# Two-layer modulated transformer with grouped-query and windowed attention and feed-forward

A Trainium2 kernel in Tile, and a series of changes to it. Each change is traced through the code, then its result is given.

The kernel runs two transformer layers over 512 grid tokens and 256 context tokens, holding activations as tiles of 128 partitions and splitting fp32 operands into a rounded F32R part and a remainder. `start` forms the modulation columns and the first normalised input, while generators such as `gqa_k` load weights, project with the TensorE and evacuate PSUM through the ScalarE and VectorE. In `mixing`, `attend` issues attention items on the TensorE in a fixed order, and `Flow` slots the remaining projections between them while `flow.live` keeps the count of tag `s` within 45 slots. Tiles of a tag share a fixed number of slots, taken at the first write and given back after the last access. Dependencies tracked per tile order the engines and DMAs.

## The inputs

The reference program's inputs, by name, type and shape:

~~~text
x: float32 [1, 512, 1024]
c: float32 [1, 1024]
ctx: float32 [1, 256, 1024]
c_ctx: float32 [1024]
w_mod: float32 [2, 1024, 6144]
b_mod: float32 [2, 6144]
norm1: float32 [2, 1024]
w_in: float32 [2, 1024, 4352]
na_rpb: float32 [2, 8, 15, 31]
q_gain: float32 [2, 64]
k_gain: float32 [2, 64]
w_pa: float32 [2, 512, 1024]
w_pb: float32 [2, 512, 1024]
w_o: float32 [2, 1024, 1024]
norm2: float32 [2, 1024]
w_ffn_in: float32 [2, 1024, 5632]
w_ffn_out: float32 [2, 2816, 1024]
final_norm: float32 [1024]
~~~

## The kernel

This version passes the check below. Parts that the changes do not touch are left out, as marked.

~~~python
from collections import deque
import numpy as np
import concourse.bass as bass
import concourse.bacc as bacc
import concourse.tile as tile
from concourse import mybir
from concourse.bass_utils import run_bass_kernel_spmd
F32 = mybir.dt.float32
F32R = mybir.dt.float32r
AF = mybir.ActivationFunctionType
ALU = mybir.AluOpType
AX = mybir.AxisListType
PSUM = bass.MemoryType.PSUM
DRAM = bass.MemoryType.DRAM
P = 128
D = 1024
KB = D // P
S = 512
CTX = 256
T = S + CTX
DEPTH = 2
HD = 64
GRID_W, GRID_H = 64, 8
WIN_W = 16
FF = 2816
FB = FF // P
CHUNKS = ((0, 6), (6, 6), (12, 6), (18, 4))
EPS = 1e-6
QSCALE = -(HD ** -0.5)
BIG = 3.0e38
COLS = dict(nq=(0, 4), nk=(512, 4), gq=(1536, 4), gk=(2048, 1), gv=(2176, 1), ga=(2304, 8), gb=(3328, 8))
ORDER = ("gk", "gv", "gq", "nk", "nq", "ga", "gb")
BLOCK = {}
# ... lines 34 to 37 left out
COL = 0.216 / 512
PASS = 0.109
SLOTS = 45
ATT_P, ATT_PT = 3, 8
RESERVE = 8.0
HEAD = 4
SHIFTS = (6, 7)
EARLY = 0.95
def drain(steps):
    while True:
        try:
            next(steps)
        except StopIteration as e:
            return e.value
class Until:
    def __init__(self, t, all=False):
        self.t, self.all = t, all
class Filler:
    def __init__(self, steps, cost, slots, keep=0):
        self.steps, self.cost, self.slots, self.keep = steps, cost, slots, keep
        self.state = 0
        self.wake = 0.0
class Flow:
    def __init__(self, fillers, live, pace):
        self.clock = 0.0
        self.held = 0.0
        self.fillers = fillers
        self.live = live
        self.pace = pace
        self.spent = 0.0
        self.cur = None
    def until(self, latency, all=False):
        return Until(self.clock + latency, all)
    def fits(self, f):
        return self.live + f.slots + f.keep <= SLOTS
# ... lines 73 to 120 left out
    def rest(self, t):
        times = [f.wake for f in self.fillers if f.state == 2] + [self.held]
        self.clock = min([v for v in times if v > self.clock] + [t])
# ... lines 124 to 142 left out
    def force(self, ready):
        while not ready():
            if not self.fill():
                self.rest(self.clock + 0.5)
class Item:
    def __init__(self, scores, turns, values, free, ready, cost, done=None):
        self.scores, self.turns, self.values, self.done = scores, turns, values, done
        self.free, self.ready, self.cost = free, ready, cost
        self.at = 0.0
class Trunk:
    def __init__(self, tc, nc, dram):
        self.tc, self.nc, self.d = tc, nc, dram
        self.uid = 0
    def name(self, s):
        self.uid += 1
        return f"{s}{self.uid}"
    def slot(self, n, dt=F32, cols=T):
        return self.spool.tile([P, cols], dt, tag="s", name=self.name(n))
    def ps(self, tag, n="ps", cols=512):
        if tag not in self.pbufs:
            tag = "t" if "t" in self.pbufs else "a"
        return self.psum.tile([P, cols], F32, tag=tag, bufs=self.pbufs[tag], name=self.name(n))
    def raw(self, src, cols=D, pool=None):
        t = (pool or self.wpool).tile([P, cols], F32, tag="wr", name=self.name("wr"))
        if len(src.shape) == 3:
            self.nc.sync.dma_start(t[:].rearrange("p (j c) -> p j c", j=src.shape[0]), src.rearrange("j p c -> p j c"))
        else:
            self.nc.sync.dma_start(t, src)
        return t
    def weight(self, src, cols, eng=None):
        nc = self.nc
        raw = self.raw(src, cols)
        hi = self.wpool.tile([P, cols], F32R, tag="wh", name=self.name("wh"))
        nc.scalar.activation(hi, raw, AF.Copy)
        lo = self.wpool.tile([P, cols], F32R, tag="wl", name=self.name("wl"))
        (eng or nc.gpsimd).tensor_tensor(lo, raw, hi[:].bitcast(F32), op=ALU.subtract)
        return hi, lo
    def steps(self, ps, w, rhs, a, b, nk=KB, first=0):
        nc = self.nc
        whi, wlo = w
# ... lines 183 to 191 left out
    def gemm(self, *args):
        drain(self.steps(*args))
    def halves(self, src, n, tag="s"):
        nc = self.nc
        hi, lo = self.slot("hi", F32R), self.slot("lo", F32R)
# ... lines 197 to 199 left out
    def constants(self, pool):
        nc, d = self.nc, self.d
        def load(n, shape):
            t = pool.tile(shape, F32, name=n + "_sb")
            nc.sync.dma_start(t, d[n])
            return t
        self.ccol = load("ccol", [P, KB * 2])
        self.ident = load("ident", [P, P])
        self.silu(self.ccol, pool.tile([P, KB * 2], F32, name="silu_t"))
# ... lines 209 to 211 left out
        self.cos, self.sin = [pool.tile([P, S], F32, name=n) for n in ("cos_sb", "sin_sb")]
        self.ones = pool.tile([P, 1], F32, name="ones")
        nc.vector.memset(self.ones, 1.0 / D)
        self.hones = pool.tile([P, 2], F32, name="hones")
# ... lines 216 to 218 left out
        self.expo = pool.tile([P, 16], F32, name="expo")
        nc.vector.memset(self.expo, -0.5)
        self.qgain = pool.tile([P, DEPTH], F32, name="qgain")
        nc.vector.tensor_scalar(self.qgain, self.gain[:, 0:DEPTH], QSCALE, None, op0=ALU.mult)
        self.mod = [pool.tile([P, 2, 48], F32, name=f"mod{l}") for l in range(DEPTH)]
        self.A = [[pool.tile([P, 2, KB], F32, name=f"A{l}_{i}") for i in range(2)] for l in range(DEPTH)]
        self.G = [[pool.tile([P, 2, KB], F32, name=f"G{l}_{i}") for i in range(2)] for l in range(DEPTH)]
    def conditions(self, pool):
        crow = pool.tile([P, 2, D], F32, name=self.name("crow"))
        junk = pool.tile([P, D], F32, name=self.name("junk"))
# ... lines 229 to 237 left out
    def mod_one(self, l, n, crow, junk):
# ... lines 239 to 243 left out
        nc.vector.tensor_tensor_reduce(
            w, w, crow[:, 0], 1.0, 0.0, ALU.mult, ALU.add, self.mod[l][:, 0, n : n + 1])
    def mod_bias(self, l, lo, up):
        for s in range(2 if l == 0 or up <= 16 else 1):
            m = self.mod[l][:, s, lo:up]
            self.nc.vector.tensor_tensor(m, m, self.bmod[:, l, lo:up], op=ALU.add)
    def derive(self, l, i):
        nc = self.nc
        for s in range(2 if l == 0 or i == 0 else 1):
            o = 24 * i
            nc.vector.scalar_tensor_tensor(
                self.A[l][i][:, s], self.mod[l][:, s, o + 8 : o + 16], 1.0, self.norms[:, 2 * l + i],
                op0=ALU.add, op1=ALU.mult)
# ... lines 257 to 261 left out
    def square(self, x, a, b, pool, acc):
        nc = self.nc
        n = b - a
        if acc is None:
            acc = pool.tile([P, S], F32, tag="acc", name=self.name("acc"))
            nc.scalar.activation(acc[:, :n], x[:, a:b], AF.Square)
            return acc
        sq = pool.tile([P, S], F32, tag="sq", name=self.name("sq"))
# ... lines 270 to 272 left out
    def rstd(self, acc, n, pool):
        nc = self.nc
        st = self.ps("a", "st")
        nb = n // P
        for t in range(nb):
            nc.tensor.matmul(st[:, t : t + 1], acc[:, t * P : (t + 1) * P], self.ones, start=True, stop=True)
        return self.spread(st, nb, pool)
    def spread(self, st, nb, pool):
        nc = self.nc
        r = pool.tile([P, 4], F32, tag="rs", name=self.name("rs"))
# ... lines 283 to 293 left out
    def modulate(self, l, i, k, x, rb, a, b, h, pool):
        nc = self.nc
        s = int(a >= S)
        if len(h[0]) == k:
            h[0].append(self.slot("h", F32R))
            h[1].append(self.slot("hl", F32R))
        hi, lo = h[0][k], h[1][k]
        u = pool.tile([P, S], F32, tag="u", name=self.name("u"))[:, : b - a]
        g = self.A[l][i][:, s, k : k + 1]
        sh = self.mod[l][:, s, 24 * i + k : 24 * i + k + 1]
        nc.vector.scalar_tensor_tensor(u, x[k][:, a:b], g, rb[:, : b - a], op0=ALU.mult, op1=ALU.mult)
        nc.scalar.activation(hi[:, a:b], u, AF.Identity, bias=sh)
        nc.vector.scalar_tensor_tensor(
            lo[:, a:b], u, sh, hi[:, a:b].bitcast(F32), op0=ALU.add, op1=ALU.subtract)
    def start(self, h, pool, others):
        nc, d = self.nc, self.d
        mod = self.mod[0]
        crow = [pool.tile([P, D], F32, tag="row", name=self.name("crow")) for _ in range(2)]
        junk = [pool.tile([P, D], F32, tag="row", name=self.name("junk")) for _ in range(2)]
        for s in range(2):
            for half in range(2):
                cp = self.ps("a", "cp")
                for j in range(4):
                    c = 2 * (4 * half + j) + s
                    nc.tensor.matmul(
                        cp[:, j * P : (j + 1) * P], self.ccol[:, c : c + 1].to_broadcast([P, P]), self.ident,
                        start=True, stop=True)
                nc.scalar.activation(crow[s][:, half * 512 : half * 512 + 512], cp, AF.Copy)
        mp = self.ps("a", "mp")
        def product(k, w, c):
            for j in range(KB):
                nc.tensor.matmul(
                    mp[:, c : c + 2], w[:, j * P : (j + 1) * P], self.ccol[:, 2 * j : 2 * j + 2],
                    start=(j == 0), stop=(j == KB - 1), skip_group_check=True)
            for s in range(2):
                nc.vector.tensor_tensor(
                    mod[:, s, k : k + 1], mp[:, c + s : c + s + 1], self.bmod[:, 0, k : k + 1], op=ALU.add)
        def scale(k):
            w = self.raw(d["wmodT"][k], pool=pool)
            for s in range(2):
                nc.vector.tensor_tensor_reduce(
                    junk[0], w, crow[s], 1.0, 0.0, ALU.mult, ALU.add, mod[:, s, k : k + 1])
        for k in (8, 9):
            scale(k)
        head = [lambda i=i: product(16 - HEAD + i, self.raw(d["wmod0"][i], pool=pool), 2 * i) for i in range(HEAD)]
        for step in head:
            step()
        x, acc = [], []
        for k in range(KB):
            x.append(self.slot("x"))
            nc.sync.dma_start(x[k], d["x"][k])
        for k in range(KB):
            sq = pool.tile([P, T], F32, tag="qt", name=self.name("sq"))
            nc.scalar.activation(sq, x[k], AF.Square)
            if k % 4 == 0:
                acc.append(sq)
            else:
                eng = nc.gpsimd if k < 4 else nc.vector
                eng.tensor_tensor(acc[-1], acc[-1], sq, op=ALU.add)
        nc.vector.tensor_tensor(acc[1], acc[1], acc[0], op=ALU.add)
        rb = [self.rstd(acc[1][:, a:b], b - a, pool) for a, b in ((0, S), (S, T))]
        for k in range(10, 16 - HEAD):
            scale(k)
        self.mod_bias(0, 8, 16 - HEAD)
        self.derive(0, 0)
        for k in range(KB):
            sh = [mod[:, s, k : k + 1] for s in range(2)]
            if k in SHIFTS:
                i = HEAD + SHIFTS.index(k)
                product(k, self.raw(d["wmod0"][i], pool=pool), 2 * i)
            else:
                w = self.raw(d["wmodT"][k], pool=pool)
                nc.vector.tensor_tensor_reduce(junk[0], w, crow[0], 1.0, 0.0, ALU.mult, ALU.add, sh[0])
                nc.gpsimd.tensor_tensor(junk[1], w, crow[1], op=ALU.mult)
                nc.scalar.activation(junk[1], junk[1], AF.Copy, accum_out=sh[1])
                nc.vector.tensor_tensor(sh[0], sh[0], self.bmod[:, 0, k : k + 1], op=ALU.add)
            self.modulate(0, 0, k, x, rb[0], 0, S, h, pool)
            if k % 2 == 0:
                for g in others[k // 2 : k // 2 + 1]:
                    next(g)
        for t, n in ((self.cos, "cos"), (self.sin, "sin")):
            nc.sync.dma_start(t, d[n])
        return x, rb[1]
    def project(self, w, h, spans, evac, tag="g"):
        for a, b in spans:
            ps = self.ps(tag, "pj")
            yield from self.steps(ps, w, h, a, b)
            evac(ps[:, : b - a], a, b)
            yield self.pause(1.4, self.pbufs.get(tag) == 1)
    def load(self, l, what, j):
        return self.weight(self.d["win"][l, BLOCK[what, j]], D, self.nc.vector if what == "nk" and j < 2 else None)
    def pause(self, latency, all=False):
        return self.flow.until(latency, all) if self.flow else Until(0.0)
    def rope(self, t, pool):
        nc = self.nc
        sh = pool.tile([P, T], F32, tag="qt", name=self.name("sh"))[:, :S]
        nc.vector.stream_shuffle(sh, t[:, :S], [i ^ 1 for i in range(32)])
        nc.gpsimd.tensor_tensor(sh, sh, self.sin, op=ALU.mult)
        nc.vector.tensor_tensor(t[:, :S], t[:, :S], self.cos, op=ALU.mult)
        nc.vector.tensor_tensor(t[:, :S], t[:, :S], sh, op=ALU.add)
    def head_rstd(self, sq, n, pool):
        nc = self.nc
        st = self.ps("b", "st")
        nb = n // P
        for t in range(nb):
            nc.tensor.matmul(st[:, 2 * t : 2 * t + 2], sq[:, t * P : (t + 1) * P], self.hones, start=True, stop=True)
        r = self.small.tile([P, 16], F32, tag="hr", name=self.name("hr"))
        nc.vector.tensor_scalar(r[:, : 2 * nb], st[:, : 2 * nb], EPS, None, op0=ALU.add)
        nc.gpsimd.tensor_tensor(r[:, : 2 * nb], r[:, : 2 * nb], self.expo[:, : 2 * nb], op=ALU.pow)
        return r
    def head_square(self, t, sq, gain):
        nc = self.nc
        def evac(ps, a, b):
            nc.scalar.activation(sq[:, a:b], ps, AF.Square)
            nc.scalar.activation(t[:, a:b], ps, AF.Copy, scale=gain)
        return evac
    def gqa_k(self, l, h, spans, pool, out):
        nc = self.nc
        w = self.load(l, "gk", 0)
        yield Until(0.0)
        kg = pool.tile([P, T], F32, tag="qt", name=self.name("kg"))
        sq = pool.tile([P, T], F32, tag="qt", name=self.name("sq"))
        yield from self.project(
            w, h, spans, self.head_square(kg, sq, self.gain[:, DEPTH + l : DEPTH + l + 1]))
        r = self.head_rstd(sq, T, pool)
        yield Until(0.0)
        rx = pool.tile([P, T], F32, tag="qt", name=self.name("rx"))
        nc.vector.tensor_copy(
            rx[:].rearrange("p (a b) -> p a b", b=HD), r[:, :12].unsqueeze(2).to_broadcast([P, 12, HD]))
        for a, b in spans:
            rb = self.ps("t", "rb")
            for t in range(a, b, P):
                nc.tensor.matmul(rb[:, t - a : t - a + P], rx[:, t : t + P], self.ident, start=True, stop=True)
            nc.vector.tensor_tensor(kg[:, a:b], kg[:, a:b], rb[:, : b - a], op=ALU.mult)
        self.rope(kg, pool)
        for v in range(2):
            two = [self.slot("kk", F32R) for _ in range(2)]
            row = slice(v * HD, (v + 1) * HD)
            for o in (0, HD):
                to = slice(o, o + HD)
                nc.scalar.activation(two[0][to], kg[row], AF.Copy)
                nc.vector.tensor_tensor(two[1][to], kg[row], two[0][to].bitcast(F32), op=ALU.subtract)
            out.append(two)
    def gqa_v(self, l, h, spans, pool, out):
        nc = self.nc
        w = self.load(l, "gv", 0)
        yield Until(0.0)
        vt = pool.tile([P, T], F32, tag="qt", name=self.name("vt"))
        yield from self.project(
            w, h, spans, lambda ps, a, b: nc.scalar.activation(vt[:, a:b], ps, AF.Copy))
        for _ in range(2):
            out.append(self.slot("v", F32R))
        for a, b in spans:
            tp = self.ps("t", "tv")
            for t in range(a, b, P):
                nc.tensor.transpose(tp[:, t - a : t - a + P], vt[:, t : t + P], self.ident)
            src = tp[:, : b - a].rearrange("p (t v c) -> p v t c", v=2, c=HD)
            for v in range(2):
                o = out[v][:].rearrange("p (t x c) -> p x t c", x=2, c=HD)[:, :, a // P : b // P]
                nc.scalar.activation(o[:, 0], src[:, v], AF.Copy)
                nc.vector.tensor_tensor(o[:, 1], src[:, v], o[:, 0].bitcast(F32), op=ALU.subtract)
    def gqa_q(self, l, j, h, spans, pool, out):
        nc = self.nc
        n = spans[-1][1]
        w = self.load(l, "gq", j)
        yield Until(0.0)
        qg = pool.tile([P, T], F32, tag="qt", name=self.name("qg"))
        sq = pool.tile([P, T], F32, tag="qt", name=self.name("sq"))
        yield from self.project(w, h, spans, self.head_square(qg, sq, self.qgain[:, l : l + 1]))
        r = self.head_rstd(sq, n, pool)
        yield n // P * PASS * 2
        nr = self.small.tile([P, 16], F32, tag="hr", name=self.name("nr"))
        nc.vector.tensor_scalar(nr[:, : n // HD], r[:, : n // HD], -1.0, None, op0=ALU.mult)
        self.rope(qg, pool)
        for v in range(2):
            t = self.slot("q", F32R)
            a, b = (0, HD) if v == 0 else (HD, 0)
            row = slice(v * HD, (v + 1) * HD)
            nc.scalar.activation(t[a : a + HD, :n], qg[row, :n], AF.Copy)
            nc.vector.tensor_tensor(
                t[b : b + HD, :n], qg[row, :n], t[a : a + HD, :n].bitcast(F32), op=ALU.subtract)
            out[2 * j + v] = (t, r, nr, v)
    def na_k(self, l, j, h, spans, keys):
        nc = self.nc
        w = self.load(l, "nk", j)
        yield Until(0.0)
        def evac(ps, a, b):
            for v in range(2):
                if a == 0:
                    keys[2 * j + v] = self.slot("k", F32R)
                t = keys[2 * j + v]
                row = slice(v * HD, (v + 1) * HD)
                nc.scalar.activation(t[0:HD, a:b], ps[row], AF.Copy)
                nc.vector.tensor_tensor(t[HD:P, a:b], ps[row], t[0:HD, a:b].bitcast(F32), op=ALU.subtract)
        yield from self.project(w, h, spans, evac)
    def na_v(self, l, half, h, vals):
        nc = self.nc
        vw = [self.weight(self.d["win"][l, NV0 + 2 * half + g], D) for g in range(2)]
        yield Until(0.0)
        for tp in range(3):
            ps = self.ps("g", "pv")
            for t in range(2):
                tok = slice((2 * tp + t) * P, (2 * tp + t + 1) * P)
                for k in range(KB):
                    whi, wlo = vw[k // 4]
                    c = slice((k % 4) * 256, (k % 4 + 1) * 256)
                    for i, (a, b) in enumerate(((h[0], whi), (h[1], whi), (h[0], wlo))):
                        nc.tensor.matmul(
                            ps[:, t * 256 : t * 256 + 256], a[k][:, tok], b[:, c],
                            start=(k == 0 and i == 0), stop=(k == KB - 1 and i == 2))
                    yield 3 * 256 * COL
            for v in range(4):
                if tp == 0:
                    vals[4 * half + v] = self.slot("v", F32R)
                o = vals[4 * half + v][:].rearrange("p (t x c) -> p x t c", x=2, c=HD)[:, :, 2 * tp : 2 * tp + 2]
                src = ps[:].rearrange("p (t c) -> p t c", t=2)[:, :, v * HD : (v + 1) * HD]
                nc.scalar.activation(o[:, 0], src, AF.Copy)
                nc.vector.tensor_tensor(o[:, 1], src, o[:, 0].bitcast(F32), op=ALU.subtract)
            yield self.pause(2.2, self.pbufs.get("g") == 1)
    def na_q(self, l, j, h, spans, qs):
        nc = self.nc
        n = spans[-1][1]
        w = self.load(l, "nq", j)
        yield Until(0.0)
        two = []
        def evac(ps, a, b):
            moves = [(64, 512, 0), (0, 64, 448)] if a < S else [(0, b - a, a)]
            for v in range(2):
                if a == 0:
                    two.append((self.slot("qh", F32R), self.slot("ql", F32R)))
                hi, lo = two[v]
                row = slice(v * HD, (v + 1) * HD)
                for f, u, o in moves:
                    to = slice(o, o + u - f)
                    nc.scalar.activation(hi[row, to], ps[row, f:u], AF.Copy, scale=QSCALE)
                    nc.vector.scalar_tensor_tensor(
                        lo[row, to], ps[row, f:u], QSCALE, hi[row, to].bitcast(F32), op0=ALU.mult, op1=ALU.subtract)
        yield from self.project(w, h, spans, evac)
        for v in range(2):
            row, oth = slice(v * HD, (v + 1) * HD), slice((1 - v) * HD, (2 - v) * HD)
            for t in two[v]:
                nc.sync.dma_start(t[oth, :n].bitcast(F32), t[row, :n].bitcast(F32))
            qs[2 * j + v] = two[v]
    def soften(self, p, s, pool):
        nc = self.nc
        r = pool.tile([P, 1], F32, tag="rc", bufs=4, name=self.name("rc"))
        nc.vector.reciprocal(r, s)
        nc.vector.tensor_scalar(p, p, r, None, op0=ALU.mult)
    def split_t(self, tp, pool):
        nc = self.nc
        hi = pool.tile([P, 512], F32R, tag="pt", name=self.name("pth"))
        lo = pool.tile([P, 512], F32R, tag="pt", name=self.name("ptl"))
        nc.scalar.activation(hi, tp, AF.Copy)
        nc.vector.tensor_tensor(lo, tp, hi[:].bitcast(F32), op=ALU.subtract)
        return hi, lo
    def join(self, y, out, head, moves, pool):
        nc = self.nc
        ys = pool.tile([P, 256], F32, tag="ys", bufs=2, name=self.name("ys"))
        nc.scalar.activation(ys[0:HD], y[HD:P, 0:256], AF.Copy)
        row = slice(HD * (head % 2), HD * (head % 2) + HD)
        for a, b, o in moves:
            nc.vector.tensor_tensor(out()[row, o : o + b - a], y[0:HD, a:b], ys[0:HD, a:b], op=ALU.add)
    def gqa_pair(self, head, q, kk, val, out, i, pool, done=None):
        nc = self.nc
        qt, r, nr, v = q
        ps_, pts = [], []
        def scores(b):
            s = self.ps("s", "sc", 1024)
            for k, first in ((kk[0], True), (kk[1], False)):
                for lo, up in ((0, S), (S, T)):
                    nc.tensor.matmul(s[:, lo:up], qt[:, b * P : (b + 1) * P], k[:, lo:up], start=first, stop=not first)
            m = pool.tile([P, 2], F32, tag="m", bufs=4, name=self.name("m"))
            nc.vector.tensor_reduce(m[:, 0:1], s[:, :T], axis=AX.X, op=ALU.min)
            c = 2 * b + v
            nc.vector.tensor_tensor(m[:, 0:1], m[:, 0:1], r[:, c : c + 1], op=ALU.mult)
            p = pool.tile([P, T], F32, tag="p", name=self.name("p"))
            nc.scalar.activation(p, s[:, :T], AF.Exp, bias=m[:, 0:1], scale=nr[:, c : c + 1], accum_out=m[:, 1:2])
            self.soften(p, m[:, 1:2], pool)
            ps_.append(p)
        def turn(k):
            tp = self.ps("t", "tp")
            for b in range(2):
                for j in range(2):
                    nc.tensor.transpose(
                        tp[:, (2 * j + b) * P : (2 * j + b + 1) * P], ps_[b][:, (k + j) * P : (k + j + 1) * P], self.ident)
            pts.append(self.split_t(tp, pool))
        def values():
            y = self.ps("b", "y")
            for hl in range(2):
                for k in range(6):
                    j = k % 2
                    nc.tensor.matmul(
                        y[:, 0:256], val[:, k * P : (k + 1) * P], pts[k // 2][hl][:, j * 256 : (j + 1) * 256],
                        start=(hl == 0 and k == 0), stop=(hl == 1 and k == 5))
            self.join(y, out, head, [(0, 256, 256 * i)], pool)
        return Item(
            [lambda b=b: scores(b) for b in (2 * i, 2 * i + 1)], [lambda k=k: turn(k) for k in (0, 2, 4)], values,
            3.6, 4.6, (2 * T * COL, 4 * PASS, 12 * 256 * COL), done)
    def ctx_item(self, head, score, val, out, r, nr, v, pool, done):
        nc = self.nc
        ps_, pts = [], []
        def scores():
            s = self.ps("s", "cs", 1024)
            score(s)
            m = pool.tile([P, 4], F32, tag="mc", bufs=4, name=self.name("m"))
# ... lines 599 to 603 left out
            p = pool.tile([P, 512], F32, tag="p", name=self.name("p"))
# ... lines 605 to 628 left out
        return Item([scores], [turn], values, 3.6, 5.0, (4 * 256 * COL, 4 * PASS, 4 * 256 * COL), done)
    def gqa_ctx(self, head, q, kk, val, out, pool, done=None):
        qt, r, nr, v = q
        def score(s):
            for b in range(2):
                for k, first in ((kk[0], True), (kk[1], False)):
                    self.nc.tensor.matmul(
                        s[:, b * 256 : (b + 1) * 256], qt[:, S + b * P : S + (b + 1) * P], k[:, S:T],
                        start=first, stop=not first)
        return self.ctx_item(head, score, val, out, r, nr, v, pool, done)
    def na_ctx(self, head, q, k, val, out, pool, done=None):
        def score(s):
            for b in range(2):
                for i in range(2):
                    self.nc.tensor.matmul(
                        s[:, b * 256 : (b + 1) * 256], q[i][:, S + b * P : S + (b + 1) * P], k[:, S:T],
                        start=(i == 0), stop=(i == 1))
        return self.ctx_item(head, score, val, out, None, None, 0, pool, done)
    def na_pair(self, head, q, k, val, bias, out, i, pool, done=None):
        nc = self.nc
        zs, pt = [], []
        def scores(b):
            s = self.ps("s", "sc", 1024)
            if b < 3:
                parts = [(0, 256, P * b)]
            else:
                parts = [(0, P, P * b), (P, 256, 0)]
            parts.append((256, 512, S))
            for hl in range(2):
                for j, (lo, up, src) in enumerate(parts):
                    nc.tensor.matmul(
                        s[:, lo:up], q[hl][:, b * P : (b + 1) * P], k[:, src : src + up - lo],
                        start=(hl == 0 and j == 0), stop=(hl == 1 and j == len(parts) - 1), skip_group_check=True)
            m = pool.tile([P, 2], F32, tag="m", bufs=4, name=self.name("m"))
            z = pool.tile([P, 512], F32, tag="p", name=self.name("z"))
            kind = (0, 1, 1, 2)[b]
            add = bias[:].rearrange("p (k c) -> p k c", c=256)[:, kind :: 3 - kind]
            halves = lambda t: t.rearrange("p (k c) -> p k c", c=256)
            nc.vector.tensor_tensor_reduce(
                halves(z[:]), halves(s[:, 0:512]), add, 1.0, BIG, ALU.add, ALU.min, m[:, 0:1])
            nc.scalar.activation(z, z, AF.Exp, bias=m[:, 0:1], scale=-1.0, accum_out=m[:, 1:2])
            self.soften(z, m[:, 1:2], pool)
            zs.append(z)
        def turn(c):
            tp = self.ps("t", "tp")
            for b in range(2):
                for j in range(2):
                    to = 2 * j + b if c else 2 * b + j
                    nc.tensor.transpose(
                        tp[:, to * P : (to + 1) * P], zs[b][:, (2 * c + j) * P : (2 * c + j + 1) * P], self.ident)
            pt.append(self.split_t(tp, pool))
        def values():
            y = self.ps("b", "y")
            m0 = 2 * i
            todo = [(4, 1, 0, 0, 256), (5, 1, 256, 0, 256), (m0 + 1, 0, 128, 0, 256), (m0, 0, 0, 0, 128),
                    ((m0 + 2) % 4, 0, 384, 128, 256)]
            for hl in range(2):
                for n, (kb, c, src, lo, up) in enumerate(todo):
                    nc.tensor.matmul(
                        y[:, lo:up], val[:, kb * P : (kb + 1) * P], pt[c][hl][:, src : src + up - lo],
                        start=(hl == 0 and n == 0), stop=(hl == 1 and n == 4), skip_group_check=True)
            self.join(y, out, head, [(0, 256, 64)] if i == 0 else [(0, 192, 320), (192, 256, 0)], pool)
        return Item(
            [lambda b=b: scores(b) for b in (2 * i, 2 * i + 1)], [lambda c=c: turn(c) for c in range(2)], values,
            1.6, 3.2, (4 * 256 * COL, 4 * PASS, 10 * PASS), done)
    def attend(self, items):
# ... lines 695 to 698 left out
        for make in items + [None]:
# ... lines 700 to 707 left out
            if prev:
                for t in prev.turns:
# ... lines 710 to 712 left out
                    turned.append(flow.clock + 1.5)
                yield Until(turned[-1] + 0.2)
                turned.popleft()
                prev.values()
                yield prev.cost[2]
                turned.append(flow.clock + 1.1)
                if prev.done:
                    prev.done()
            prev = cur
    def prologue(self, l, h, spans, pool, at):
        joint = [(0, S), (S, T)]
        return [self.gqa_k(l, h, joint, pool, at.kk), self.gqa_v(l, h, joint, pool, at.vv),
                self.gqa_q(l, 0, h, spans, pool, at.gqs)]
    def prologue_end(self, l, h, todo, at):
        gk, gv, gq = todo
        nk = [self.na_k(l, j, h, [(0, S), (S, T)], at.keys) for j in range(2)]
        reach(gk)
        reach(gv)
        if l == 0:
            reach(gq)
        reach(gk)
        next(gq)
        drain(gv)
        next(nk[0])
        reach(nk[0])
        drain(gk)
        drain(nk[0])
        drain(gq)
        drain(nk[1])
    def mixing(self, l, h, last, at):
        nc, tc, d = self.nc, self.tc, self.d
        joint = [(0, S), (S, T)]
        spans = joint[:1] if last else joint
        n = spans[-1][1]
        block = 3 * D * n // P * COL
        whole = 3 * D * T // P * COL
        vals, qs, ya, yb, gates = {}, {}, {}, {}, []
        gqs, keys, bias = at.gqs, at.keys, {}
        self.pbufs = dict(s=2, t=2, g=2)
        yd = [self.dpool.tile([P, T], F32, name=f"yd{l}_{j}") for j in range(4)]
        with (
            tc.tile_pool(name=f"psA{l}", bufs=1, space=PSUM, reuse_waits="tile") as self.psum,
            tc.tile_pool(name=f"att{l}", bufs=1, reuse_waits="tile") as pool_,
        ):
            pool = _Bufs(pool_, dict(qt=4, p=ATT_P, pt=ATT_PT))
            def gate():
                gates.append(self.slot("gt"))
                return gates[-1]
            gq = [Filler(self.gqa_q(l, j, h, spans, pool, gqs), block, 2) for j in range(1, 4)]
            nk = [Filler(self.na_k(l, j, h, joint, keys), whole, 2) for j in range(2, 4)]
            nv = [Filler(self.na_v(l, half, h, vals), 2 * whole, 4) for half in range(2)]
            nq = [Filler(self.na_q(l, j, h, spans, qs), block, 4) for j in range(4)]
            gb = [Filler(self.gate(l, "gb", j, h, spans, gate, "g"), block, 1, 6) for j in range(KB)]
            first = [gq[0], nv[0], gq[1], nk[0], gq[2], nv[1], nk[1], nq[0]]
            second = [gb[0], nq[1], gb[1], gb[2], nq[2], gb[3], gb[4], nq[3], gb[5], gb[6], gb[7]]
            ctx = 0 if last else 8 * 12 * PASS
            mine = 16 * (8 * T * COL + 12 * PASS) + ctx, 16 * (8 * 256 * COL + 18 * PASS) + ctx
            his = [sum(f.cost for f in fs) for fs in (first, second)]
            def pace(done):
                if done < mine[0]:
                    return his[0] * min(done / mine[0] / EARLY, 1)
                return his[0] + (his[1] - RESERVE) * (done - mine[0]) / mine[1]
            live = 2 * KB + 6 + 2 + 2 * 2
            self.flow = flow = Flow(first + second, live, pace)
            begun = set()
            def out(tiles, j):
                def tile():
                    if j not in tiles:
                        tiles[j] = self.slot("y")
                    return tiles[j]
                return tile
            def gqa(kind, head, i, done):
                j, g = head // 2, head // 4
                flow.force(lambda: head in gqs)
                if j not in begun:
                    begun.add(j)
                    flow.live += 1
                if kind:
                    return self.gqa_ctx(head, gqs[head], at.kk[g], at.vv[g], out(yb, j), pool, done)
                return self.gqa_pair(head, gqs[head], at.kk[g], at.vv[g], out(yb, j), i, pool, done)
            def gqa_done(head):
                if head % 2:
                    nc.sync.dma_start(yd[head // 2][:, :n], yb[head // 2][:, :n])
                    flow.live -= 3
                if head % 4 == 3:
                    flow.live -= 3
            def na(kind, head, i, done):
                j = head // 2
                flow.force(lambda: head in qs)
                if j + 4 not in begun:
                    begun.add(j + 4)
                    flow.live += 1
                if head not in bias:
                    t = bias[head] = self.wpool.tile([P, D], F32, tag="wr", name=self.name("bias"))
                    nc.sync.dma_start(t[:, 0 : 3 * 256], d["rpb"][l, head])
                    t = t[:].rearrange("p (k c) -> p k c", c=256)
                    nc.gpsimd.memset(t[:, 3], 0.0)
                    nc.gpsimd.tensor_tensor(
                        t[:, 0:3], t[:, 3:4].to_broadcast([P, 3, 256]), t[:, 0:3], op=ALU.subtract)
                if kind:
                    return self.na_ctx(head, qs[head], keys[head], vals[head], out(ya, j), pool, done)
                return self.na_pair(head, qs[head], keys[head], vals[head], bias[head], out(ya, j), i, pool, done)
            def na_done(head):
                flow.live -= 4
            parts = [(0, 0), (0, 1)] + ([] if last else [(1, 0)])
            items = []
            for what, end in ((gqa, gqa_done), (na, na_done)):
                for head in range(8):
                    for m, (kind, i) in enumerate(parts):
                        done = (lambda end=end, head=head: end(head)) if m == len(parts) - 1 else None
                        items.append(lambda a=(kind, head, i, done), what=what: what(*a))
            with tc.manual_schedule(engines={mybir.EngineType.PE}):
                flow.run(self.attend(items))
            self.flow = None
        return [ya[j] for j in range(4)], yd, gates
    def gate(self, l, what, j, h, spans, make, tag):
        w = self.load(l, what, j)
        yield Until(0.0)
        t = []
        def evac(ps, a, b):
            if a == 0:
                t.append(make())
            self.nc.scalar.activation(t[0][:, a:b], ps, AF.Tanh, scale=0.5)
        yield from self.project(w, h, spans, evac, tag)
    def merge(self, l, h, ya, yd, gates, spans, pool, beside):
# ... lines 838 to 845 left out
        for br, (gname, y) in enumerate((("gb", yb), ("ga", ya))):
# ... lines 847 to 851 left out
            for j in range(KB):
                if br == 0 and j < len(gates):
                    t = gates[j]
                else:
                    t = pool.tile([P, T], F32, tag="qt", name=self.name("t"))
# ... lines 857 to 899 left out
    def ffn(self, l, h2, x, spans, groups, done, pool, beside):
        nc, d = self.nc, self.d
        for c0, c in CHUNKS:
            ph = ([], [])
            for f in range(c0, c0 + c):
                here = groups if f < 2 else spans
                wa = self.weight(d["wfi"][l, 2 * f], D)
                t = pool.tile([P, T], F32, tag="qt", name=self.name("t"))
# ... lines 908 to 944 left out
    def run(self):
# ... lines 946 to 948 left out
        with (
            tc.tile_pool(name="const", bufs=1) as cpool,
            tc.tile_pool(name="small", bufs=1) as small,
            tc.tile_pool(name="w", bufs=1) as wpool,
            tc.tile_pool(name="s", bufs=SLOTS) as self.spool,
            tc.tile_pool(name="dram", bufs=1, space=DRAM) as self.dpool,
        ):
# ... lines 956 to 960 left out
            with (
                tc.tile_pool(name="ps0", bufs=1, space=PSUM, reuse_waits="tile") as self.psum,
                tc.tile_pool(name="n0", bufs=1, reuse_waits="tile") as pool_,
            ):
                pool = _Bufs(pool_, dict(rs=2, row=4, wr=6), dict(qt=self.spool, u=self.spool))
                self.constants(cpool)
                at = Front()
                todo = self.prologue(0, h, joint, pool, at)
                x, rb = self.start(h, pool, todo)
                for g in todo:
                    reach(g)
                for k in range(KB):
                    sh = self.mod[0][:, 1, k : k + 1]
                    if k not in SHIFTS:
                        nc.vector.tensor_tensor(sh, sh, self.bmod[:, 0, k : k + 1], op=ALU.add)
                    self.modulate(0, 0, k, x, rb, S, T, h, pool)
                self.prologue_end(0, h, todo, at)
            xd = [self.dpool.tile([P, S], F32, name=f"xd{k}") for k in range(KB)]
            for l in range(DEPTH):
                last = l == DEPTH - 1
                spans = joint[:1] if last else joint
                groups = [(0, 256), (256, 512)] if last else joint
                n = spans[-1][1]
                ya, yd, gates = self.mixing(l, h, last, at)
                self.pbufs = dict(a=5, g=3)
                with (
                    tc.tile_pool(name=f"psM{l}", bufs=1, space=PSUM, reuse_waits="tile") as self.psum,
                    tc.tile_pool(name=f"m{l}", bufs=1, reuse_waits="tile") as pool_,
                ):
                    pool = _Bufs(pool_, dict(norm, qt=5))
                    beside = []
                    if not last:
# ... lines 993 to 1005 left out
                        def gate2():
                            self.mod_bias(0, 40, 48)
                            self.gates(0, 1)
# ... lines 1009 to 1024 left out
                    def final(acc, a, b):
                        rb = self.rstd(acc, b - a, pool)
                        for k in range(KB):
                            o = pool.tile([P, S], F32, tag="u", name=self.name("o"))[:, : b - a]
                            nc.vector.scalar_tensor_tensor(
                                o, x[k][:, a:b], self.norms[:, 2 * DEPTH, k : k + 1], rb[:, : b - a],
                                op0=ALU.mult, op1=ALU.mult)
                            nc.sync.dma_start(d["out"][k, :, a:b], o)
                    self.ffn(l, h2, x, spans, groups, final if last else following, pool, beside)
                    if not last:
                        at = Front()
                        todo = self.prologue(l + 1, h, joint[:1], pool, at)
                        for g in todo:
                            next(g)
                        for g in todo:
                            reach(g)
                        self.prologue_end(l + 1, h, todo, at)
def reach(g):
    while not isinstance(next(g), Until):
        pass
class Front:
    def __init__(self):
        self.kk, self.vv, self.gqs, self.keys = [], [], {}, {}
class _Bufs:
    def __init__(self, pool, bufs, other=None):
        self.pool, self.bufs, self.other = pool, bufs, other or {}
    def tile(self, shape, dt, tag=None, bufs=None, name=None):
        if tag in self.other:
            return self.other[tag].tile([P, T], dt, tag="s", name=name)
        return self.pool.tile(shape, dt, tag=tag, bufs=bufs or self.bufs[tag], name=name)
def _positions():
    i = (np.arange(S) - 64) % S
    return (i % GRID_H) * GRID_W + i // GRID_H
# ... lines 1058 to 1078 left out
    def blocks(m):
        k, n = m.shape
        return m.reshape(k // P, P, n // P, P).transpose(2, 1, 0, 3).reshape(n // P, P, k)
# ... lines 1082 to 1113 left out
def kernel(**inputs):
    arrays = _layout({k: np.asarray(v) for k, v in inputs.items()})
    nc = bacc.Bacc("TRN2", target_bir_lowering=False, num_devices=1, dynamic_dma_scratch_size=32)
    dram = {k: nc.dram_tensor(k, v.shape, mybir.dt.from_np(v.dtype), kind="ExternalInput").ap() for k, v in arrays.items()}
    dram["out"] = nc.dram_tensor("out", (KB, P, S), F32, kind="ExternalOutput").ap()
# ... lines 1119 to 1126 left out
~~~

## The check

Each version is built for the chip and then run in the instruction-level simulator with its race detector on. The run must end, and the outputs must be finite and agree with the reference within bounds. A version can fail by a data race (a PSUM bank conflict among them), a semaphore race, a deadlock, NaN or inf, wrong values, a read of memory that it has not written, or a refusal by the build. The simulator fills memory that was never written with NaN and refuses most reads of bytes that still belong to an earlier tile. Tile gives a tile its slot at its first write; tiles of one tag take their slots in the order in which the code first writes them, while other ready work may be reordered; a deadlock over slots is found when the kernel is built.

## Change 1, to the kernel above

~~~diff
--- before.py
+++ after.py
@@ -416,7 +416,6 @@
         yield from self.project(
             w, h, spans, self.head_square(kg, sq, self.gain[:, DEPTH + l : DEPTH + l + 1]))
         r = self.head_rstd(sq, T, pool)
-        yield Until(0.0)
         rx = pool.tile([P, T], F32, tag="qt", name=self.name("rx"))
         nc.vector.tensor_copy(
             rx[:].rearrange("p (a b) -> p a b", b=HD), r[:, :12].unsqueeze(2).to_broadcast([P, 12, HD]))
@@ -723,22 +722,6 @@
         joint = [(0, S), (S, T)]
         return [self.gqa_k(l, h, joint, pool, at.kk), self.gqa_v(l, h, joint, pool, at.vv),
                 self.gqa_q(l, 0, h, spans, pool, at.gqs)]
-    def prologue_end(self, l, h, todo, at):
-        gk, gv, gq = todo
-        nk = [self.na_k(l, j, h, [(0, S), (S, T)], at.keys) for j in range(2)]
-        reach(gk)
-        reach(gv)
-        if l == 0:
-            reach(gq)
-        reach(gk)
-        next(gq)
-        drain(gv)
-        next(nk[0])
-        reach(nk[0])
-        drain(gk)
-        drain(nk[0])
-        drain(gq)
-        drain(nk[1])
     def mixing(self, l, h, last, at):
         nc, tc, d = self.nc, self.tc, self.d
         joint = [(0, S), (S, T)]
@@ -763,10 +746,10 @@
             nv = [Filler(self.na_v(l, half, h, vals), 2 * whole, 4) for half in range(2)]
             nq = [Filler(self.na_q(l, j, h, spans, qs), block, 4) for j in range(4)]
             gb = [Filler(self.gate(l, "gb", j, h, spans, gate, "g"), block, 1, 6) for j in range(KB)]
-            first = [gq[0], nv[0], gq[1], nk[0], gq[2], nv[1], nk[1], nq[0]]
+            first = [gq[0], nv[0], gq[1], nk[0], nv[1], gq[2], nk[1], nq[0]]
             second = [gb[0], nq[1], gb[1], gb[2], nq[2], gb[3], gb[4], nq[3], gb[5], gb[6], gb[7]]
             ctx = 0 if last else 8 * 12 * PASS
-            mine = 16 * (8 * T * COL + 12 * PASS) + ctx, 16 * (8 * 256 * COL + 18 * PASS) + ctx
+            mine = 16 * (12 * T * COL + 12 * PASS) + ctx, 16 * (8 * 256 * COL + 18 * PASS) + ctx
             his = [sum(f.cost for f in fs) for fs in (first, second)]
             def pace(done):
                 if done < mine[0]:
@@ -968,13 +951,18 @@
                 todo = self.prologue(0, h, joint, pool, at)
                 x, rb = self.start(h, pool, todo)
                 for g in todo:
-                    reach(g)
+                    while not isinstance(next(g), Until):
+                        pass
                 for k in range(KB):
                     sh = self.mod[0][:, 1, k : k + 1]
                     if k not in SHIFTS:
                         nc.vector.tensor_tensor(sh, sh, self.bmod[:, 0, k : k + 1], op=ALU.add)
                     self.modulate(0, 0, k, x, rb, S, T, h, pool)
-                self.prologue_end(0, h, todo, at)
+                for g in todo:
+                    while not isinstance(next(g), Until):
+                        pass
+                for g in todo + [self.na_k(0, j, h, joint, at.keys) for j in range(2)]:
+                    drain(g)
             xd = [self.dpool.tile([P, S], F32, name=f"xd{k}") for k in range(KB)]
             for l in range(DEPTH):
                 last = l == DEPTH - 1
@@ -1036,12 +1024,13 @@
                         todo = self.prologue(l + 1, h, joint[:1], pool, at)
                         for g in todo:
                             next(g)
-                        for g in todo:
-                            reach(g)
-                        self.prologue_end(l + 1, h, todo, at)
-def reach(g):
-    while not isinstance(next(g), Until):
-        pass
+                            while not isinstance(next(g), Until):
+                                pass
+                        for g in todo[:2]:
+                            while not isinstance(next(g), Until):
+                                pass
+                        for g in todo + [self.na_k(l + 1, j, h, joint, at.keys) for j in range(2)]:
+                            drain(g)
 class Front:
     def __init__(self):
         self.kk, self.vv, self.gqs, self.keys = [], [], {}, {}
~~~

The change inlines `reach`, drops `prologue_end` and a yield in `gqa_k` so that the prologue generators drain one after another, swaps `nv[1]` with `gq[2]`, and raises a pace constant. Two things are to be checked: whether `rx` and `sh` can get `qt` slots while `vt` and `qg` are still live, and whether the fillers ahead of `gq[2]` fit in `SLOTS` when `flow.force` needs its heads.

In the layer-1 prologue the pool has `qt=5`. The loops run both spans of `gk` and `gv` and the single span of `gq`, so five tiles are written: `sq` and `kg`, `vt`, then `sq` and `qg`. `drain` of `gk` issues `head_rstd`, whose matmuls are the last readers of its `sq`. That slot goes to `rx`, last read by the `rb` matmuls, and then to `sh`, last read by the final add of `rope`. One slot serves both in turn while the other four stay held. In layer 0 `qt` maps to `self.spool`: 16 `h`, 8 `x`, the five and these two make 31 of 45.

`live` starts at 28. Ahead of `gq[2]` stand 2 + 4 + 2 + 2 + 4 = 14 slots. Head 6 is the first to need `gq[2]`. By then three `begun` entries have added 3, and `gqa_done` has taken 3 off for head 1 and 6 for head 3. That gives 36, and `gq[2]` brings it to 38, so `fits` holds. The raised constant enters `pace` alone.

Verdict: it passes the check.

Result: the version passed the check.

## Change 2, to the kernel above

~~~diff
--- before.py
+++ after.py
@@ -426,13 +426,17 @@
                 nc.tensor.matmul(rb[:, t - a : t - a + P], rx[:, t : t + P], self.ident, start=True, stop=True)
             nc.vector.tensor_tensor(kg[:, a:b], kg[:, a:b], rb[:, : b - a], op=ALU.mult)
         self.rope(kg, pool)
+        hi = pool.tile([P, T], F32R, tag="qt", name=self.name("khi"))
+        lo = pool.tile([P, T], F32R, tag="qt", name=self.name("klo"))
+        nc.scalar.activation(hi, kg, AF.Copy)
+        nc.vector.tensor_tensor(lo, kg, hi[:].bitcast(F32), op=ALU.subtract)
         for v in range(2):
-            two = [self.slot("kk", F32R) for _ in range(2)]
-            row = slice(v * HD, (v + 1) * HD)
-            for o in (0, HD):
-                to = slice(o, o + HD)
-                nc.scalar.activation(two[0][to], kg[row], AF.Copy)
-                nc.vector.tensor_tensor(two[1][to], kg[row], two[0][to].bitcast(F32), op=ALU.subtract)
+            two = []
+            for src in (hi, lo):
+                t = self.slot("kk", F32R)
+                for o in (0, HD):
+                    nc.sync.dma_start(t[o : o + HD].bitcast(F32), src[v * HD : (v + 1) * HD].bitcast(F32))
+                two.append(t)
             out.append(two)
     def gqa_v(self, l, h, spans, pool, out):
         nc = self.nc
~~~

The change splits `kg` once into full-height `hi` and `lo` tiles of tag `qt` and fills the four `kk` tiles from them by DMA instead of per-half engine writes. Two things are to be checked: whether `klo` can get a `qt` slot while `kg`, `khi` and `qg` are live, and whether the DMAs write every partition of each `kk` tile with the rows of its own `v`.

In layer 1 `qt=5`, and the first spans write `sq` and `kg`, `vt`, `sq` and `qg`. Before `drain(gk)`, `prologue_end` has issued `head_rstd` for `gk` and, through `next(gq)`, for `gq`, and `drain(gv)` has issued the transposes. Both `sq` tiles and `vt` then have all their readers behind them, so only `kg` and `qg` are held. `rx`, `sh` and `khi` take the three freed slots. `klo` takes the slot of `rx`, last read by the `rb` matmuls, or of `sh`, last read in `rope`; both stand ahead of it. In layer 0 the tag maps to 45 slots: 16 `h`, 8 `x`, five, two `v`, two `k` and these four make 37.

For each `v`, the DMAs with `o` = 0 and `o` = 64 fill partitions 0 to 63 and 64 to 127 over all columns, both from rows `v * HD` to `(v + 1) * HD`. `two` is rounded part, then remainder, the order `scores` uses. Both sides are bitcast to `F32`; the Trainium skill, "DMA: Bandwidth & Descriptors", says a float32r destination would be a cast, which the sync queue cannot do.

Verdict: it passes the check.

Result: the version passed the check.

## Change 3, on top of change 1

~~~diff
--- before.py
+++ after.py
@@ -425,13 +425,17 @@
                 nc.tensor.matmul(rb[:, t - a : t - a + P], rx[:, t : t + P], self.ident, start=True, stop=True)
             nc.vector.tensor_tensor(kg[:, a:b], kg[:, a:b], rb[:, : b - a], op=ALU.mult)
         self.rope(kg, pool)
+        hi = pool.tile([P, T], F32R, tag="qt", name=self.name("khi"))
+        lo = pool.tile([P, T], F32R, tag="qt", name=self.name("klo"))
+        nc.scalar.activation(hi, kg, AF.Copy)
+        nc.vector.tensor_tensor(lo, kg, hi[:].bitcast(F32), op=ALU.subtract)
         for v in range(2):
-            two = [self.slot("kk", F32R) for _ in range(2)]
-            row = slice(v * HD, (v + 1) * HD)
-            for o in (0, HD):
-                to = slice(o, o + HD)
-                nc.scalar.activation(two[0][to], kg[row], AF.Copy)
-                nc.vector.tensor_tensor(two[1][to], kg[row], two[0][to].bitcast(F32), op=ALU.subtract)
+            two = []
+            for src in (hi, lo):
+                t = self.slot("kk", F32R)
+                for o in (0, HD):
+                    nc.sync.dma_start(t[o : o + HD].bitcast(F32), src[v * HD : (v + 1) * HD].bitcast(F32))
+                two.append(t)
             out.append(two)
     def gqa_v(self, l, h, spans, pool, out):
         nc = self.nc
~~~

The change splits `kg` once into `hi` and `lo` tiles of tag `qt` and copies their halves into the `kk` tiles by DMA. Two things are to be checked: whether a `qt` slot can be freed for `klo` while `kg`, `khi`, `vt`, `qg` and its `sq` are held, and whether that release is independent of the first writes of `kk` and `v` in tag `s`.

When `gk` is drained in layer 1, `qt=5` is fully used: `kg`, `vt`, `sq` and `qg` hold four slots, and the fifth has passed from the `sq` of `gk` to `rx`, `sh` and `khi`. `klo` is computed from `kg`, so `kg` stays. `vt` was written for both spans before the drain, and its readers are the `nc.tensor.transpose` calls of `gqa_v`. They stand later in the code, but ready work may move ahead of a waiting write.

In tag `s` the four `kk` tiles are first written before the two `v` tiles. A `kk` tile filled from `lo` needs `klo`, so the evacuations into `out[v]` must wait for `klo`. The transposes write only `tp`. With `dict(a=5, g=3)`, `ps` sends `t` to `a`, and `st`, two `rb` and two `tp` are exactly 5 slots, so both `tp` tiles can sit unevacuated. The chain is transposes, `vt` released, `klo`, `kk`, `v`, `tp` released. It never returns to its start. In layer 0 the tag has 45 slots, and 16 `h`, 8 `x`, five, `rx`, `sh`, `khi` and `klo` use 33.

Verdict: it passes the check.

Result: the version passed the check.
